# A change to a kernel

A Trainium2 kernel in raw Bass. Each change is traced through the code before it is run; then its result is given, and at the end why.

## The inputs

From the reference program:

~~~python
D_MODEL = 2048
BATCH = 1
SEQ = 256
DEPTH = 1
HEAD_DIM = 128
N_ATTN_HEADS = 8
ATTN_WIDTH = N_ATTN_HEADS * HEAD_DIM
N_CONV_GROUPS = 8
CONV_CH = N_CONV_GROUPS * HEAD_DIM
MIX_WIDTH = ATTN_WIDTH + CONV_CH
IN_COLS = 3 * ATTN_WIDTH + 2 * CONV_CH
CONV_K = 31
MOBA_BLOCK = 256
MOBA_TOPK = 3
Q_CHUNK = 128
D_FF = -(-8 * D_MODEL // (3 * 256)) * 256
N_MOD = 6
RMS_EPS = 1e-6
LN_EPS = 1e-5
NEG_INF = -1e30
CTX_LEN = 256
GRID_W = 64
N_MIXERS = 3
MIXER_NA = 0
MIXER_GMLP = 1
MIXER_CONV = 2
NA_HEADS = 16
HEAD_DIM_2 = D_MODEL // NA_HEADS
WIN_H = 8
WIN_W = 16
QROWS = 2
GM_WIDTH = 2 * D_MODEL
GM_GROUPS = 16
GM_GROUP_DIM = GM_WIDTH // GM_GROUPS
GM_CHUNK = 128
FFN_DIM = 5504
EPS = 1e-6
_drawn_inputs = setup_inputs
def setup_inputs(seed=0):
    out = dict(first_inputs(seed))
    for name, value in second_inputs(seed + 1).items():
        if name != "x":
            out[name + "_2"] = value
    return out
def setup_inputs(seed=0):
    import zlib
    import numpy as np
    out = dict(_drawn_inputs(seed))
    spreads = {}
    factors = {'mix_pre_g': 8.0,
     'mix_post_g': 8.0,
     'conv_b': 5.942,
     'conv_ln_g': 8.0,
     'conv_ln_b': 8.0,
     'ffn_pre_g': 7.252,
     'ffn_post_g': 8.0,
     'norm_mix_g_2': 8.0,
     'b_ada_2': 3.362,
     'na_q_g_2': 8.0,
     'na_k_g_2': 8.0,
     'na_rpb_2': 8.0,
     'ffn_conv_b_2': 42.974,
     'norm_ffn_g_2': 8.0}
    for name, (base, spread) in spreads.items():
        noise = np.random.default_rng([zlib.crc32(name.encode()), seed]).standard_normal(out[name].shape)
        drawn = base * np.exp(spread * noise) if base else spread * noise
        out[name] = __import__('jax').numpy.asarray(drawn.astype(out[name].dtype))
    for name, factor in factors.items():
        out[name] = (out[name] * factor).astype(out[name].dtype)
    return out
~~~

## The kernel

This version passes the check below. Parts that the changes do not touch are left out, as marked.

~~~python
from contextlib import ExitStack
import concourse.bass as bass
from concourse import mybir
F32 = mybir.dt.float32
F32R = mybir.dt.float32r
ALU = mybir.AluOpType
ACT = mybir.ActivationFunctionType
AX = mybir.AxisListType.X
P = 128
D = 2048
KD = D // P
SEQ = 256
NT = SEQ // P
HD = 128
C = 512
GH = C // HD
TILE = 1024
RING = 4
CT = KD * C // TILE
H1 = 8
TAPS = 31
FF1 = 5632
FF2 = 5504
NCH = FF1 // C
TAILC = FF2 - (NCH - 1) * C
# ... lines 26 to 38 left out
T_FF1 = T_OUT1 + 2 * KD
T_DOWN1 = T_FF1 + 2 * NCH * CT
T_QKV2 = T_DOWN1 + 2 * (FF1 // P)
T_OUT2 = T_QKV2 + 12 * CT
T_FF2 = T_OUT2 + 2 * KD
T_DOWN2 = T_FF2 + 2 * NCH * CT
T_END = T_DOWN2 + 2 * (FF2 // P)
UNITS = 2 * KD
def program(nc, ins, out):
    ctx = ExitStack()
    with ctx:
        names = [0]
        base = -(-nc.sbuf_base // 64) * 64
        def at(name, shape, offset, dt=F32):
            return nc.alloc_sbuf_tensor_at(name, shape, dt, offset=base + offset)
        KB = 1024
        x = at("x", [P, NT, D], 0)
        tmp = at("tmp", [P, D], 16 * KB)
        nat_a = at("nat_a", [P, NT, C], 16 * KB)
        nat_b = at("nat_b", [P, NT, C], 20 * KB)
        prob = at("prob", [P, 2, C], 20 * KB)
        prob_1 = at("prob_1", [P, 4, SEQ], 20 * KB)
        h_hi = at("h_hi", [P, KD, SEQ], 24 * KB, F32R)
        h_lo = at("h_lo", [P, KD, SEQ], 40 * KB, F32R)
        junk = at("junk", [P, D], 40 * KB)
        raw = at("raw", [P, RING, TILE], 56 * KB)
        w_hi = at("w_hi", [P, RING, TILE], 72 * KB, F32R)
        w_lo = at("w_lo", [P, RING, TILE], 88 * KB, F32R)
        ada = at("ada", [P, 2, TILE], 104 * KB)
        acc0 = at("acc0", [P, D], 112 * KB)
        acc1 = at("acc1", [P, D], 120 * KB)
        ff = at("ff", [P, 48, SEQ], 128 * KB)
# ... lines 71 to 83 left out
        E = 176 * KB
# ... lines 85 to 90 left out
        ctx_n = [at("ctx_n0", [P, D], E + 8 * KB), at("ctx_n1", [P, D], E - 4 * KB)]
        post1 = at("post1", [P, D], 160 * KB)
        post2 = at("post2", [P, D], E + 8 * KB)
# ... lines 94 to 101 stand in the diff
        out_bufs = (at("gy_o", [P, NT, TILE], 144 * KB), at("scr_o", [P, NT, TILE], 168 * KB))
        down_bufs = (at("gy_d", [P, NT, TILE], 32 * KB), at("scr_d", [P, NT, TILE], 48 * KB))
        h_f = at("h_f", [P, 2, C], E + 20 * KB)
# ... lines 105 to 116 left out
        ident = at("ident", [P, P], S0)
# ... lines 118 to 120 left out
        fcw = at("fcw", [P, 4, 86], S0 + 1664)
# ... lines 122 to 124 left out
        stat = at("stat", [P, 64], S0 + 4704)
# ... lines 126 to 129 left out
        ps = ctx.enter_context(nc.psum_tensor("ps", [P, 8, C], F32))
# ... lines 131 to 135 left out
        def sem(name):
            return ctx.enter_context(nc.semaphore(name))
        raw_landed = [sem(f"raw_landed{i}") for i in range(RING)]
        hi_ready = sem("hi_ready")
        lo_ready = sem("lo_ready")
        tile_used = sem("tile_used")
# ... lines 142 to 151 left out
        ada_used = sem("ada_used")
# ... lines 153 to 165 left out
        tr_free = [sem(f"tr_free{i}") for i in range(2)]
        pair_free = [sem(f"pair_free{i}") for i in range(3)]
# ... lines 168 to 194 left out
        fhi_ready = sem("fhi_ready")
        flo_ready = sem("flo_ready")
# ... lines 197 to 202 stand in the diff
        M, m = {}, 0
        for name, n in (("vec", 2), ("start", 8), ("a_g1", 4), ("a_sh2", 2), ("att1a", 4), ("a_sh2b", 2),
                        ("ln", 1), ("att1", 4), ("a_sc2", 1), ("x2", 4), ("a_g2", 2),
                        ("b_sh1", 2), ("b_sc1", 2), ("lat", 4), ("ctx", 4), ("b_g1", 2),
                        ("qkv2", 14), ("b_sh2", 1), ("qkv2b", 10), ("att2", 4), ("b_sc2", 1), ("x7", 4),
                        ("b_g2", 2), ("end", 0)):
            M[name] = m
# ... lines 210 to 216 stand in the diff
        ORDER1 = [*range(GH), *range(H1, KD), *range(GH, H1)]
        ORDER2 = list(range(KD))
        BESIDE = 3
        PH_OUT1, PH_DOWN1, PH_OUT2, PH_DOWN2 = range(4)
# ... lines 221 to 309 left out
                def one(i, j):
                    if j < CT:
                        tile_cols(T0 + CT + i * (2 * CT), j, w_u, j, off + i * C)
                    else:
                        tile_cols(T0 + CT + i * (2 * CT), j, w_g, j - CT, i * C + C)
# ... lines 315 to 518 left out
        def _(act):
# ... lines 520 to 529 left out
            def chunk_wait(T, j):
                act.wait_ge(tile_used, T + (j + RING))
# ... lines 532 to 561 left out
            def first_chunk(T, n0, m_, idx, extra=lambda n: None):
                modulated(n0, m_, 0, idx)
                for n in range(CT):
                    if n < 3:
                        modulated(n0, m_, n + 1, idx)
                    extra(n)
                    hi(T, n + 3)
# ... lines 569 to 676 left out
            def stage_hi(dst, k):
                act.activation(dst, ff[:, bass.ds(k, 1), :].rearrange("p o n -> p (o n)"), ACT.Copy).then_inc(fhi_ready, 1)
# ... lines 679 to 733 left out
            for i in range(2):
# ... lines 735 to 751 left out
                for n in range(2 * CT, 3 * CT):
                    if i == 1 and n == 3 * CT - 1:
                        act.wait_ge(dev_ready, 1)
                        act.activation(tmp[:, :], ff[:, 8:16, :].rearrange("p g n -> p (g n)"), ACT.Square).then_inc(sq_ready, 1)
                    mixer_hi(T + n + 3)
                    conv_products(conv_rounds(n))
                chunk_wait(T, 3 * CT)
# ... lines 759 to 769 left out
                act.activation(rstd_ln[:, :], ps[:, 7, 0:SEQ], ACT.Sqrt, bias=eps_ln[:, :]).then_inc(tr_free[1], 1)
# ... lines 771 to 773 left out
                for g in range(H1):
                    act.activation(ff[:, 8 + g, :], ff[:, 8 + g, :], ACT.Silu,
                                   scale=cvec[:, H1 + g:H1 + g + 1], bias=cvec[:, 2 * H1 + g:2 * H1 + g + 1])\
                        .then_inc(silu_done, 1)
                act.wait_ge(silu_done, H1)
                attention(PER_GROUP, M["att1"], NT, lambda h: slice(GH + h, GH + h + 1),
                          lambda u: out_tile(T_OUT1, ORDER1, BESIDE + 1 + u), tight=True)
            act.wait_ge(o_used, UNITS1)
# ... lines 782 to 797 stand in the diff
                        stage_hi(f_hi[:, j, :], i * RING + j)
                for m in range(RING * a, RING * b):
                    one(m, m % K)
                    if m == K + RING:
                        half_stats(norm, phase)
                        late()
                with act.Fori(b, 2 * K // RING) as i:
                    for j in range(RING):
                        hi(T0 + i * RING, j)
                        stage_hi(f_hi[:, j, :], i * RING + (j - K))
                for m in range(2 * K // RING * RING, 2 * K):
                    one(m, m - K)
            def gate_act():
# ... lines 811 to 816 stand in the diff
            with act.Fori(0, NCH - 1) as i:
# ... lines 818 to 836 stand in the diff
                T = T_QKV2 + i * (3 * CT)
                Mb = i * 7 + (M["qkv2"] + shift)
                SQ = i * 3 + 1
                def squares(b, n):
# ... lines 841 to 843 left out
                    act.activation(stat[:, 16:24], stat[:, 8:16], ACT.Sqrt, scale=1.0 / HD,
                                   bias=eps_rms[:, :]).then_inc(head_std, 1)
                def transposed(dst, m_, at_):
                    for b in range(2):
                        act.wait_ge(tr_done[b], m_ + 1)
                        act.activation(dst[:, 2 * b:2 * b + 2, at_:at_ + SEQ],
                                       ps[:, 6 + b, :].rearrange("p (g n) -> p g n", g=2), ACT.Copy).then_inc(tr_free[b], 1)
                chunk_wait(T, CT)
# ... lines 852 to 856 left out
                chunk_wait(T, 2 * CT)
# ... lines 858 to 864 left out
                chunk_wait(T, 3 * CT)
                for half, b in ((0, 2), (1, 0)):
                    for t in range(NT):
                        s = act.activation(v_n[:, NT * half + t, :], ps[:, 2 * b + t, :], ACT.Copy)
                    s.then_inc(pair_free[b], 1)
# ... lines 870 to 880 left out
            attention(3 * PER_GROUP + UNITS1, M["att2"], 2 * NT, lambda h: slice(3 * GH + h, 3 * GH + h + 1),
                      lambda u: out_tile(T_OUT2, ORDER2, BESIDE + 1 + u), tight=True)
            act.wait_ge(o_used, UNITS1 + 32)
# ... lines 884 to 922 stand in the diff
            def link(ins_, off=0):
                steps[0] += 1
                ins_.then_inc(dve_step, 1)
                dve.wait_ge(dve_step, off + steps[0])
            def lo(T, j):
                s = j % RING
                dve.wait_ge(hi_ready, T + (j + 1))
                dve.tensor_tensor(w_lo[:, s, :], raw[:, s, :], w_hi[:, s, :].bitcast(F32), ALU.subtract).then_inc(lo_ready, 1)
            def unit(n, k, half, vec, acc, then_ctx=None):
                dve.wait_ge(ada_landed[half], n * 8 + (16 - 8 * half - 40 * UNITS))
                dve.wait_ge(ada_used, n + 1)
# ... lines 934 to 940 left out
                ins_.then_inc(ada_used, 1)
            def scale_unit(u):
                dve.wait_ge(scale_landed[u % 2], 16 * (u // 2 + 1))
                dve.wait_ge(ada_used, UNITS * 4 + u + 1)
                a = acc1[:, u % 2 * TILE:(u % 2 + 1) * TILE]
                dve.scalar_tensor_tensor(out=a, in0=ada[:, u % 2, :], scalar=cact[:, u // 2:u // 2 + 1], in1=a,
                                         op0=ALU.mult, op1=ALU.add).then_inc(ada_used, 1)
            def clear(acc):
                dve.memset(acc[:, :], 0.0).then_inc(acc_clear, 1)
            def shift_cols(M_, idx):
                for b in range(2):
                    dve.wait_ge(tr_done[b], M_ + 1)
                    dve.tensor_copy(cols[:, idx, 8 * b:8 * b + 8], ps[:, 6 + b, 0:8]).then_inc(tr_free[b], 1)
# ... lines 954 to 959 left out
            def gate_rows(M_, post=None):
                for c in range(4):
                    b = c % 2
                    dve.wait_ge(tr_done[b], M_ + c // 2 + 1)
                    dst = acc0[:, c * C:(c + 1) * C]
                    if post is not None:
                        ins_ = dve.tensor_tensor(dst, ps[:, 6 + b, :], post[:, c * C:(c + 1) * C], ALU.mult)
                    else:
                        ins_ = dve.tensor_copy(dst, ps[:, 6 + b, :])
                    ins_.then_inc(tr_free[b], 1)
# ... lines 970 to 987 left out
            def first_chunk(T, n0, m_, units, extra=lambda n: None):
                split(n0, m_, 0, h_hi, h_lo)
                for n in range(CT):
                    if n < 3:
                        split(n0, m_, n + 1, h_hi, h_lo)
                    extra(n)
                    lo(T, n + 3)
                    units(n)
# ... lines 996 to 1159 left out
                def beside(u):
                    mixer_lo(T + 3 * CT + u + 3)
                    conv_sums(conv_rounds(u))
                    conv_taps()
# ... lines 1164 to 1166 left out
            def stage_lo(F, lo_, hi_, k):
                dve.wait_ge(fhi_ready, F + 1)
                dve.tensor_tensor(lo_, ff[:, bass.ds(k, 1), :].rearrange("p o n -> p (o n)"), hi_.bitcast(F32),
                                  ALU.subtract).then_inc(flo_ready, 1)
# ... lines 1171 to 1223 left out
            dve.wait_ge(tr_free[1], M["ln"] + 1)
            link(dve.reciprocal(rstd_ln[:, :], rstd_ln[:, :]))
            dve.tensor_tensor(cv, cv, rstd_ln[:, :].unsqueeze(1).to_broadcast([P, H1, SEQ]), ALU.mult).then_inc(ln_ready, 1)
# ... lines 1227 to 1238 left out
            def gate_up_1(start, end, units):
                with dve.Fori(start, end) as i:
# ... lines 1241 to 1245 left out
                    for n in range(CT, 2 * CT):
                        lo(T, n + 3)
                        units(i, n)
# ... lines 1249 to 1258 stand in the diff
            def u_g2(i, n):
                for u in range(n * 12 // 16, (n + 1) * 12 // 16):
                    unit(i * 12 + (UNITS * 5 + u), i * 6 + u // 2, u % 2, 0, acc0)
# ... lines 1262 to 1285 left out
            def u_sc1(i, n):
                if n % 2 == 1:
                    u = n // 2
# ... lines 1289 to 1305 stand in the diff
                            down_tile(T0, F0, m, m % K)
                            if m == K + RING + 1:
                                half_gated(norm, phase, down_bufs)
                            middle(m)
                    with dve.Fori(start, end) as i:
                        for j in range(RING):
                            down_tile(T0, F0, j, i * RING + (j - start // b * K), i)
                            units(i, j)
                for m in range(2 * K // RING * RING, 2 * K):
                    down_tile(T0, F0, m, m - K)
# ... lines 1316 to 1355 left out
            def qkv2(i, looped, shift=0, sec=0, following=True):
# ... lines 1357 to 1407 left out
            boundary(12, PH_OUT2, T_FF2, out_bufs, False)
            first_chunk(T_FF2, 32, M["x7"], lambda n: None)
# ... lines 1410 to 1454 stand in the diff
                            times_gate(i, GH)
                        units(i, n - CT)
                    assert steps[0] - before == S
                steps[0] += (end - start - 1) * S
                off[0] = 0
            def u_g2b(i, n):
                if n % 2 == 0:
# ... lines 1462 to 1488 stand in the diff
                if not (isinstance(m_, int) and m_ == 0):
                    pe.wait_ge(tr_free[b], m_)
            def chunk_tile(T, j0, j, targets, width=C):
                s = (j0 + j) % RING
                pe.wait_ge(lo_ready, T + (j0 + j + 1 + RING))
                for (hi_, lo_, pair, use) in targets:
                    if j == 0:
                        pe.wait_ge(pair_free[pair], use + 1)
                    for kk in range(2):
                        k = 2 * j + kk
                        wh = w_hi[:, s, kk * width:(kk + 1) * width]
                        wl = w_lo[:, s, kk * width:(kk + 1) * width]
                        for t in range(NT):
                            o = ps[:, 2 * pair + t, 0:width]
                            a = slice(t * P, (t + 1) * P)
                            pe.matmul(o, hi_[:, k, a], wh, start=(k == 0), stop=False)
                            pe.matmul(o, hi_[:, k, a], wl, start=False, stop=False)
                            mm = pe.matmul(o, lo_[:, k, a], wh, start=False, stop=(k == KD - 1))
                mm.then_inc(tile_used, 1)
            def chunk(T, j0, targets, width=C, middle=None):
                for j in range(CT):
                    if j == 4 and middle is not None:
                        middle()
                    chunk_tile(T, j0, j, targets, width)
            def columns_tile(T, j0, j, pair, use, width=C):
                s = (j0 + j) % RING
                pe.wait_ge(lo_ready, T + (j0 + j + 1 + RING))
                if j == 0:
                    pe.wait_ge(pair_free[pair], use + 1)
                for kk in range(2):
                    k = 2 * j + kk
                    for g in range(width // P):
                        o = ps[:, 2 * pair + g // 2, g % 2 * SEQ:(g % 2 + 1) * SEQ]
                        a = slice(kk * width + g * P, kk * width + (g + 1) * P)
                        pe.matmul(o, w_hi[:, s, a], h_hi[:, k, :], start=(k == 0 and g % 2 == 0), stop=False)
                        pe.matmul(o, w_hi[:, s, a], h_lo[:, k, :], start=False, stop=False)
# ... lines 1525 to 1533 stand in the diff
                    for g in range(2 * b, min(2 * b + 2, groups)):
                        for t in range(NT):
                            mm = pe.transpose(ps[:, 6 + b, (g % 2 * NT + t) * P:(g % 2 * NT + t + 1) * P],
                                              src[:, t, g * P:(g + 1) * P], ident[:, :])
                    mm.then_inc(tr_done[b], 1)
            def sum_columns(acc, m_, bank=6):
                for b in range(2):
                    bank_free(b, m_)
                    for k in range(8):
                        kk = 8 * b + k
                        mm = pe.matmul(ps[:, bank + b, k:k + 1], acc[:, kk * P:(kk + 1) * P], ones[:, 0:1],
                                       start=True, stop=True)
                    mm.then_inc(tr_done[b], 1)
            def sum_rows(m_, acc=acc0):
                for c in range(4):
                    b = c % 2
                    bank_free(b, m_ + c // 2)
                    pe.matmul(ps[:, 6 + b, :], ones[:, :], acc[:, c * C:(c + 1) * C], start=True, stop=True)\
                        .then_inc(tr_done[b], 1)
            def scaled_rows(src, slot, m_, e, xn):
                for o in range(NT):
# ... lines 1555 to 1557 left out
                    for k in range(4):
                        kk = 4 * e + k
                        mm = pe.matmul(ps[:, 6 + t, k * P:(k + 1) * P], src(t)[:, kk * P:(kk + 1) * P],
                                       diag[:, slot + t, :], start=True, stop=True)
                    mm.then_inc(tr_done[t], 1)
            def first_chunk(T, tile, m_, xn, n0, extra=lambda j: None):
                rows = lambda e: scaled_rows(lambda t: x[:, t, :], 0, m_, e, xn)
                rows(0)
                rows(1)
                for j in range(CT):
                    if j == 1 or j == 3:
                        rows(2 + j // 2)
                    extra(j)
                    if j % 2 == 0:
                        pe.wait_ge(hlo_ready, n0 + j + 2)
                    tile(T, 0, j)
            lat = (h_hi, h_lo)
# ... lines 1575 to 1663 left out
            def attention(U, Mb, nkt, first, beside, tight=False):
# ... lines 1665 to 1668 left out
                def values(u):
# ... lines 1670 to 1674 left out
                    for k in range(nkt):
                        o = ps[:, 3 if tight else 2 + u % 2, 0:P]
                        mm = pe.matmul(o, (v_1 if nkt == NT else v_n)[:, k, u // 2 * HD:(u // 2 + 1) * HD],
# ... lines 1678 to 1685 left out
                for u in range(PER_GROUP):
# ... lines 1687 to 1695 left out
                    for k in range(nkt):
                        mm = pe.transpose(ps[:, 6 + u % 2, k * P:(k + 1) * P], prob_of(u, nkt)[:, k * P:(k + 1) * P],
                                          ident[:, :])
                    mm.then_inc(tr_done[u % 2], 1)
# ... lines 1700 to 1704 left out
            for i in range(2):
                T = T_QKV1 + i * (3 * CT)
                def conv_mean():
                    if i == 1:
# ... lines 1709 to 1711 left out
                        for g in range(H1):
                            mm = pe.matmul(ps[:, 6, 0:SEQ], mean1[:, :], ff[:, H1 + g, :], start=(g == 0), stop=(g == H1 - 1))
                        mm.then_inc(tr_done[0], 1)
                def qkv_written():
                    pe.wait_ge(pair_free[2], i + (USE2["q1"] + 2))
                    pe.wait_ge(pair_free[0], i + (USE0["k1"] + 2))
                    pe.wait_ge(pair_free[1], i + (USE1["v1"] + 2))
# ... lines 1719 to 1726 left out
            pe.wait_ge(sq_ready, 1)
            bank_free(1, M["ln"])
# ... lines 1729 to 1736 stand in the diff
                        wh, wl = w_hi[:, s, c * C:(c + 1) * C], w_lo[:, s, c * C:(c + 1) * C]
                        pe.matmul(o, fh[:, a], wh, start=first, stop=False)
                        pe.matmul(o, fh[:, a], wl, start=False, stop=False)
                        mm = pe.matmul(o, fl[:, a], wh, start=False, stop=last)
                return mm
            def last_rows(T, operands):
                for t in (1, 0):
                    for j in range(RING):
                        fh, fl, F = operands(j)
                        if t:
                            pe.wait_ge(flo_ready, F + 1)
                            pe.wait_ge(lo_ready, T + (j + 1 + RING))
                        mm = row_product(T, (T + j) % RING, fh, fl, 1, False, j == RING - 1, (t,))
                        if t == 0:
                            mm.then_inc(tile_used, 1)
                    if t:
                        mm.then_inc(later_done, 1)
            def out_operands(F0, m):
                return o_hi[:, m % KD, :], o_lo[:, m % KD, :], F0 + m % KD
            def out_tile(T0, F0, m):
                fh, fl, F = out_operands(F0, m)
                pe.wait_ge(flo_ready, F + 1)
                pe.wait_ge(lo_ready, T0 + (m + 1 + RING))
                row_product(T0, m % RING, fh, fl, m // KD, m % KD == 0, m % KD == KD - 1, range(NT)).then_inc(tile_used, 1)
            def out_first(T0, F0, uses):
                for p_, u in uses:
                    pe.wait_ge(pair_free[p_], u + 1)
                for m in range(BESIDE):
                    out_tile(T0, F0, m)
            def out_rest(T0, F0, m_, late=lambda: None):
                for m in range(BESIDE + PER_GROUP, 2 * KD - RING):
                    if m == KD:
                        for b in range(2):
                            pe.wait_ge(tr_free[b], m_)
# ... lines 1771 to 1776 left out
            def second_scale():
                pe.wait_ge(half_read, 2)
                pe.wait_ge(half_squares, 2)
# ... lines 1780 to 1791 stand in the diff
            gate_up_1(3, 7)
            pe.wait_ge(ada_used, 2 + 7 * UNITS)
# ... lines 1794 to 1817 stand in the diff
                    with pe.Fori(start, end) as i:
                        for j in range(RING):
                            down_tile(T0, F0, K, j, start // b, i)
                    after()
                for m in range((2 * K - RING) // RING * RING, 2 * K - RING):
# ... lines 1823 to 1836 stand in the diff
                        lambda j: ctx_rows(j - 5) if j >= 5 else None)
            ctx_rows(3)
            pe.wait_ge(hlo_ready, 32)
            pe.wait_ge(ada_used, 2 + 9 * UNITS)
            sum_rows(M["b_g1"], acc1)
            def qkv2(i, shift=0, following=True):
                T = T_QKV2 + i * (3 * CT)
                Mb = i * 7 + (M["qkv2"] + shift)
                def q_columns():
                    pe.wait_ge(pair_free[2], i * 2 + (USE2["qkv2"] + 2))
                    to_columns(nat_a, Mb)
                def k_columns():
                    pe.wait_ge(pair_free[0], i * 2 + (USE0["qkv2"] + 2))
                    to_columns(nat_b, Mb + 1)
                    pe.wait_ge(pair_free[1], i + (USE1["kc2"] + 2))
                    to_columns(nat_a, Mb + 2)
                def v_written():
                    pe.wait_ge(pair_free[2], i * 2 + (USE2["qkv2"] + 3))
                    pe.wait_ge(pair_free[0], i * 2 + (USE0["qkv2"] + 3))
                chunk(T, CT, [(*lat, 0, i * 2 + USE0["qkv2"]), (*con, 1, i + USE1["kc2"])], middle=q_columns)
                chunk(T, 2 * CT, [(*lat, 2, i * 2 + (USE2["qkv2"] + 1)), (*con, 0, i * 2 + (USE0["qkv2"] + 1))],
                      middle=k_columns)
                if following:
                    attention(i * PER_GROUP + UNITS1, Mb + 3, 2 * NT, v_written,
                              lambda u: chunk_tile(T, 3 * CT, u, [(*lat, 2, i * 2 + (USE2["qkv2"] + 2))]))
# ... lines 1862 to 1865 left out
            pe.wait_ge(ada_used, 2 + 10 * UNITS)
# ... lines 1867 to 1869 left out
            out_first(T_OUT2, F_OUT2, ())
            attention(3 * PER_GROUP + UNITS1, M["att2"], 2 * NT, none, lambda u: out_tile(T_OUT2, F_OUT2, BESIDE + u), tight=True)
# ... lines 1872 to 1893 stand in the diff
        "norm_ffn_g_2", "w_ada_2", "b_ada_2", "na_w_qkv_2", "na_q_g_2", "na_k_g_2", "na_rpb_2", "na_w_o_2",
        "ffn_w_up_2", "ffn_conv_w_2", "ffn_conv_b_2", "ffn_w_down_2"]
# ... lines 1896 to 1909 left out
~~~

## The check

Each version is built for the chip and then run in the instruction-level simulator with its race detector on. The run must end, and the outputs must be finite and agree with the reference within bounds. A version can fail by a data race, a semaphore race, a deadlock, NaN or inf, wrong values, a read of memory that it has not written, or a refusal by the build. The simulator fills memory that was never written with NaN and refuses most reads of bytes that still belong to an earlier tile.

## Change 1, to the kernel above

~~~diff
--- before.py
+++ after.py
@@ -94,8 +94,11 @@
         sig = at("sig", [P, NT, C], E)
         conv_t = at("conv_t", [P, GH, SEQ], E + 8 * KB)
         gate_t = at("gate_t", [P, GH, SEQ], E + 12 * KB)
-        f_hi = at("f_hi", [P, RING, SEQ], 24 * KB, F32R)
-        f_lo = at("f_lo", [P, RING, SEQ], 28 * KB, F32R)
+        f_hi = at("f_hi", [P, RING, SEQ], E + 16 * KB, F32R)
+        f_lo = at("f_lo", [P, RING, SEQ], E + 20 * KB, F32R)
+        h_both = at("h_both", [P, 2, KD, SEQ], 24 * KB, F32R)
+        u_tok = at("u_tok", [P, NT, C], E + 4 * KB)
+        z_of = (at("z_gate", [P, GH, SEQ], E), at("z_up", [P, GH, SEQ], E + 4 * KB))
         o_hi = at("o_hi", [P, KD, SEQ], 24 * KB, F32R)
         o_lo = at("o_lo", [P, KD, SEQ], 40 * KB, F32R)
         junk_h = at("junk_h", [P, TILE], E + 4 * KB)
@@ -197,6 +200,8 @@
         cv_ready = sem("cv_ready")
         taps_ready = sem("taps_ready")
         ff_ready = sem("ff_ready")
+        ut_done = sem("ut_done")
+        zlo_ready = sem("zlo_ready")
         x_ready = sem("x_ready")
         dve_step = sem("dve_step")
         act_step = sem("act_step")
@@ -210,7 +215,7 @@
             m += n
         USE0 = {"a0": 0, "k1": 1, "gate1": 3, "qkv2": 3 + NCH, "gate2": 11 + NCH}
         USE1 = {"g": 0, "v1": 2, "up1": 4, "kc2": 4 + NCH, "up2": 8 + NCH}
-        USE2 = {"a1": 0, "q1": 1, "qkv2": 3}
+        USE2 = {"a1": 0, "q1": 1, "ff1": 3, "qkv2": 3 + NCH}
         F_OUT1, F_DOWN1 = 0, KD
         F_OUT2 = F_DOWN1 + 2 * (FF1 // P)
         F_DOWN2 = F_OUT2 + KD
@@ -782,16 +787,14 @@
             out_rest(T_OUT1, ORDER1, True, PH_OUT1)
             boundary(2, PH_OUT1, T_FF1, True)
             first_chunk(T_FF1, 8, M["x2"], 2)
-            def down_phase(T0, F0, K, norm, phase, after_first=lambda: None, late=lambda: None):
+            FIRST_ROWS = (2, 3, 4)
+            def down_phase(T0, F0, K, norm, phase, after_first, late=lambda: None):
                 a, b = down_parts(K)
                 def one(m, k):
                     hi(T0, m)
                     stage_hi(f_hi[:, m % RING, :], k)
-                act.wait_ge(tile_used, T0 + RING)
-                for m in range(3):
-                    stage_hi(f_hi[:, m, :], m)
+                one(3, 3)
                 after_first()
-                one(3, 3)
                 with act.Fori(1, a) as i:
                     for j in range(RING):
                         hi(T0 + i * RING, j)
@@ -811,6 +814,10 @@
                 for t in range(NT):
                     s = act.activation(sig[:, t, :], ps[:, t, :], ACT.Silu)
                 s.then_inc(pair_free[0], 1)
+            def columns_of_u(i, bank):
+                act.wait_ge(ut_done, i + 2)
+                act.activation(ff[:, bass.ds(i * GH, GH), :], ps[:, bank:bank + 2, :].rearrange("p b (g n) -> p (b g) n", g=2),
+                               ACT.Copy).then_inc(pair_free[2], 1)
             chunk_wait(T_FF1, CT)
             gate_act()
             act.dma_start(post2[:, :], ins["ffn_post_g"][0:1, :].to_broadcast([P, D])).then_inc(post_landed, 16)
@@ -818,19 +825,27 @@
                 T = T_FF1 + CT + i * (2 * CT)
                 for n in range(2 * CT):
                     hi(T, n + 3)
+                    if n == CT + 5:
+                        columns_of_u(i, 4)
                 chunk_wait(T, 2 * CT)
                 act.wait_ge(pair_free[1], i + (USE1["up1"] + 2))
                 gate_act()
             T = T_FF1 + CT + (NCH - 1) * 2 * CT
+            act.wait_ge(pair_free[2], USE2["ff1"] + NCH)
             for n in range(CT):
                 hi(T, n + 3)
+                if n in FIRST_ROWS:
+                    stage_hi(f_hi[:, FIRST_ROWS.index(n), :], FIRST_ROWS.index(n))
             act.wait_ge(pair_free[1], USE1["up1"] + NCH + 1)
             for t in range(NT):
                 act.dma_start(ctx_n[t][:, :], ins["ctx_2"][0, t * P:(t + 1) * P, :]).then_inc(ctx_landed, 16)
             def ctx_stats():
                 row_squares(2, ctx_n[1][:, :], 6, (ctx_landed, 16 * NT))
                 row_squares(3, ctx_n[0][:, :], 7)
-            down_phase(T_DOWN1, F_DOWN1, FF1 // P, True, PH_DOWN1, late=ctx_stats)
+            def last_u():
+                columns_of_u(NCH - 1, 6)
+                act.wait_ge(pair_free[2], USE2["ff1"] + NCH + 1)
+            down_phase(T_DOWN1, F_DOWN1, FF1 // P, True, PH_DOWN1, last_u, ctx_stats)
             boundary(8, PH_DOWN1, T_QKV2, True)
             first_chunk(T_QKV2, 16, M["lat"], 4, lambda n: modulated(24, M["ctx"], n - 4, 6) if n >= 4 else None)
             def qkv2(i, shift=0, following=True):
@@ -884,39 +899,53 @@
             out_rest(T_OUT2, ORDER2, False, PH_OUT2)
             boundary(12, PH_OUT2, T_FF2, False)
             first_chunk(T_FF2, 32, M["x7"], 8)
+            def z_low(pair, T, groups):
+                chunk_wait(T, (pair + 1) * CT)
+                act.activation(z_of[pair][:, 0:groups, :], ps[:, 4 * pair:4 * pair + groups, SEQ:2 * SEQ], ACT.Copy)\
+                    .then_inc(zlo_ready, 1)
             def middle_tap(pair, col, groups):
-                for b in range(2):
-                    for g in range(2 * b, min(2 * b + 2, groups)):
-                        act.activation(conv_t[:, g, :], ps[:, 2 * pair + b, g % 2 * SEQ:(g % 2 + 1) * SEQ], ACT.Identity,
-                                       scale=fcw[:, 1, bass.ds(col + g, 1)],
-                                       bias=fcw[:, 3, bass.ds(col + g, 1)]).then_inc(cv_ready, 1)
+                for g in range(groups):
+                    act.activation(conv_t[:, g, :], z_of[pair][:, g, :], ACT.Identity,
+                                   scale=fcw[:, 1, bass.ds(col + g, 1)],
+                                   bias=fcw[:, 3, bass.ds(col + g, 1)]).then_inc(cv_ready, 1)
             def gate_silu(done, groups):
                 for b in range(2):
                     act.wait_ge(taps_ready, done + (b + 1))
                     act.activation(gate_t[:, 2 * b:min(2 * b + 2, groups), :],
                                    conv_t[:, 2 * b:min(2 * b + 2, groups), :], ACT.Silu).then_inc(sig_ready, 1)
             UC = FF2 // P
-            def gate_2(i, T, groups):
+            def gate_2(i, T, groups, beside=lambda n: None):
+                z_low(0, T, groups)
                 for n in range(CT, 2 * CT):
                     hi(T, n + 3)
                     if n == CT:
                         act.wait_ge(ff_ready, i * 2 + 1)
+                        act.wait_ge(pair_free[0], i + (USE0["gate2"] + 2))
                         middle_tap(0, i * GH, groups)
                     if n == CT + 3:
                         gate_silu(i * 4, groups)
+                    beside(n - CT)
             with act.Fori(0, NCH - 1) as i:
                 T = T_FF2 + i * (2 * CT)
                 gate_2(i, T, GH)
+                z_low(1, T, GH)
                 for n in range(2 * CT, 3 * CT):
                     hi(T, n + 3)
                     if n == 2 * CT:
+                        act.wait_ge(pair_free[1], i + (USE1["up2"] + 2))
                         middle_tap(1, i * GH + UC, GH)
             T = T_FF2 + (NCH - 1) * 2 * CT
-            gate_2(NCH - 1, T, TAILC // P)
-            chunk_wait(T, 2 * CT)
-            middle_tap(1, GH * (NCH - 1) + UC, TAILC // P)
-            act.wait_ge(ff_ready, 2 * NCH + 1)
-            down_phase(T_DOWN2, F_DOWN2, FF2 // P, None, PH_DOWN2)
+            def first_rows(n):
+                if n - 3 in FIRST_ROWS:
+                    m = FIRST_ROWS.index(n - 3)
+                    stage_hi(f_hi[:, m, :], m)
+            gate_2(NCH - 1, T, TAILC // P, first_rows)
+            z_low(1, T, TAILC // P)
+            def last_taps():
+                act.wait_ge(pair_free[1], USE1["up2"] + NCH + 1)
+                middle_tap(1, GH * (NCH - 1) + UC, TAILC // P)
+                act.wait_ge(ff_ready, 2 * NCH + 1)
+            down_phase(T_DOWN2, F_DOWN2, FF2 // P, None, PH_DOWN2, last_taps)
         @block.vector
         def _(dve):
             steps = [0]
@@ -1249,10 +1278,9 @@
             def up_act(i):
                 dve.wait_ge(tile_used, T_FF1 + 2 * CT + RING + i * (2 * CT))
                 dve.wait_ge(pair_free[0], i + (USE0["gate1"] + 2))
-                for b in range(2):
-                    s = dve.tensor_tensor(ff[:, bass.ds(i * GH + 2 * b, 2), :],
-                                          ps[:, 2 + b, :].rearrange("p (g n) -> p g n", g=2),
-                                          sig[:, b, :].rearrange("p (g n) -> p g n", g=2), ALU.mult)
+                dve.wait_ge(ut_done, i + 1)
+                for t in range(NT):
+                    s = dve.tensor_tensor(u_tok[:, t, :], ps[:, 2 + t, :], sig[:, t, :], ALU.mult)
                 s.then_inc(pair_free[1], 1)
             clear(acc0)
             dve.wait_ge(acc_bias[0], 16)
@@ -1289,17 +1317,22 @@
                     unit(i * 8 + (UNITS * 7 + u - 56), i * 4 + (u // 2 - 28), u % 2, 1, acc1, tmp)
             gate_up_1(7, NCH - 1, u_sc1)
             T = T_FF1 + CT + (NCH - 1) * 2 * CT
+            FIRST_ROWS = (2, 3, 4)
+            def first_row(n, F0):
+                if n in FIRST_ROWS:
+                    m = FIRST_ROWS.index(n)
+                    stage_lo(F0 + m, f_lo[:, m, :], f_hi[:, m, :], m)
             for n in range(CT):
                 lo(T, n + 3)
+                first_row(n, F_DOWN1)
             up_act(NCH - 1)
             def down_tile(T0, F0, m, k, i=0):
                 lo(T0 + i * RING, m)
                 stage_lo(F0 + m + i * RING, f_lo[:, m % RING, :], f_hi[:, m % RING, :], k)
-            def down_phase(T0, F0, K, loops, norm, phase, middle=lambda m: None):
+            def down_phase(T0, F0, K, loops, norm, phase, middle=lambda m: None, after_first=lambda: None):
                 a, b = down_parts(K)
-                for m in range(3):
-                    stage_lo(F0 + m, f_lo[:, m, :], f_hi[:, m, :], m)
                 down_tile(T0, F0, 3, 3)
+                after_first()
                 for start, end, units in loops:
                     if start == b:
                         for m in range(RING * a, RING * b):
@@ -1410,45 +1443,50 @@
             clear(acc0)
             dve.wait_ge(acc_bias[0], 32)
             dve.tensor_copy(stat[:, 62:63], stat[:, 63:64]).then_inc(ff_ready, 1)
+            def z_sum(pair, i, groups=GH):
+                dve.wait_ge(zlo_ready, 2 * i + (pair + 1))
+                z = z_of[pair][:, 0:groups, :]
+                dve.tensor_tensor(z, ps[:, 4 * pair:4 * pair + groups, 0:SEQ], z, ALU.add).then_inc(pair_free[pair], 1)
             def outer_taps(pair, done, col, groups, CV, bs=(0, 1)):
                 for b in bs:
                     gs = range(2 * b, min(2 * b + 2, groups))
                     dve.wait_ge(cv_ready, CV + gs[-1] + 1)
                     for g in gs:
-                        z = ps[:, 2 * pair + b, g % 2 * SEQ:(g % 2 + 1) * SEQ]
+                        z = z_of[pair][:, g, :]
                         y = conv_t[:, g, 1:SEQ]
                         s = dve.scalar_tensor_tensor(out=y, in0=z[:, 0:SEQ - 1], scalar=fcw[:, 0, bass.ds(col + g, 1)],
                                                      in1=y, op0=ALU.mult, op1=ALU.add)
                     link(s, off[0])
                     for g in gs:
-                        z = ps[:, 2 * pair + b, g % 2 * SEQ:(g % 2 + 1) * SEQ]
+                        z = z_of[pair][:, g, :]
                         y = conv_t[:, g, 0:SEQ - 1]
                         s = dve.scalar_tensor_tensor(out=y, in0=z[:, 1:SEQ], scalar=fcw[:, 2, bass.ds(col + g, 1)],
                                                      in1=y, op0=ALU.mult, op1=ALU.add)
                     s.then_inc(taps_ready, 1)
-                if 1 not in bs:
-                    return
-                dve.wait_ge(taps_ready, done + 2)
-                dve.tensor_copy(stat[:, 62:63], stat[:, 63:64]).then_inc(pair_free[pair], 1)
             def times_gate(i, groups):
+                dve.wait_ge(taps_ready, i * 4 + 4)
                 for b in range(2):
                     n = min(2, groups - 2 * b)
                     dve.wait_ge(sig_ready, i * 2 + (b + 1))
                     dve.tensor_tensor(ff[:, bass.ds(i * GH + 2 * b, n), :], conv_t[:, 2 * b:2 * b + n, :],
                                       gate_t[:, 2 * b:2 * b + n, :], ALU.mult).then_inc(ff_ready, 1)
-            def gate_up_2(start, end, units):
+            def gate_up_2(start, end, units, late=lambda: None):
                 S = 4
                 with dve.Fori(start, end) as i:
                     off[0] = (i - start) * S
                     before = steps[0]
                     T = T_FF2 + i * (2 * CT)
+                    z_sum(0, i)
                     for n in range(CT, 2 * CT):
                         lo(T, n + 3)
                         if n - CT in (0, 2):
                             outer_taps(0, i * 4, i * GH, GH, i * (2 * GH), ((n - CT) // 2,))
                         units(i, n - CT)
+                    z_sum(1, i)
                     for n in range(2 * CT, 3 * CT):
                         lo(T, n + 3)
+                        if n == 2 * CT + 5:
+                            late()
                         if n - 2 * CT in (0, 2):
                             outer_taps(1, i * 4 + 2, i * GH + FF2 // P, GH, i * (2 * GH) + GH, ((n - 2 * CT) // 2,))
                         if n == 2 * CT + 4:
@@ -1462,27 +1500,32 @@
                     u = n // 2
                     unit(i * 8 + (UNITS * 11 + u), i * 4 + u // 2, u % 2, 1, acc0)
             gate_up_2(0, 4, u_g2b)
-            gate_rows(M["b_g2"])
-            gate_up_2(4, NCH - 1, lambda i, n: None)
+            gate_up_2(4, 5, lambda i, n: None, lambda: gate_rows(M["b_g2"]))
+            gate_up_2(5, NCH - 1, lambda i, n: None)
             i = NCH - 1
             T = T_FF2 + i * 2 * CT
+            z_sum(0, i, TAILC // P)
             for n in range(CT, 2 * CT):
                 lo(T, n + 3)
                 if n == CT:
                     outer_taps(0, i * 4, i * GH, TAILC // P, i * 2 * GH)
-            outer_taps(1, i * 4 + 2, i * GH + FF2 // P, TAILC // P, i * 2 * GH + TAILC // P)
-            times_gate(i, TAILC // P)
+                first_row(n - CT, F_DOWN2)
+            z_sum(1, i, TAILC // P)
+            def last_taps():
+                outer_taps(1, i * 4 + 2, i * GH + FF2 // P, TAILC // P, i * 2 * GH + TAILC // P)
+                times_gate(i, TAILC // P)
+                dve.wait_ge(ff_ready, 2 * NCH + 1)
             K = FF2 // P
-            dve.wait_ge(ff_ready, 2 * NCH + 1)
             a, b = down_parts(K)
             down_phase(T_DOWN2, F_DOWN2, K, [(1, a, lambda i, j: None), (b, 2 * K // RING, lambda i, j: None)],
-                       False, PH_DOWN2)
+                       False, PH_DOWN2, after_first=last_taps)
             boundary(14, PH_DOWN2, T_END, down_bufs, False)
         @block.tensor
         def _(pe):
             pe.sem_inc(lo_ready, RING)
             pe.sem_inc(tile_used, RING)
             pe.sem_inc(ada_used, 2 + 4 * UNITS)
+            pe.sem_inc(ut_done, 1)
             for s in pair_free:
                 pe.sem_inc(s, 1)
             def bank_free(b, m_):
@@ -1525,9 +1568,25 @@
                         mm = pe.matmul(o, w_lo[:, s, a], h_hi[:, k, :], start=False,
                                        stop=(k == KD - 1 and (g % 2 == 1 or g == width // P - 1)))
                 mm.then_inc(tile_used, 1)
-            def columns_chunk(T, j0, pair, use, width=C):
+            def wide_tile(T, j0, j, part, use, width=C):
+                s = (j0 + j) % RING
+                pe.wait_ge(lo_ready, T + (j0 + j + 1 + RING))
+                if j == 0:
+                    pe.wait_ge(pair_free[part], use + 1)
+                for kk in range(2):
+                    k = 2 * j + kk
+                    for g in range(width // P):
+                        a = slice(kk * width + g * P, kk * width + (g + 1) * P)
+                        pe.matmul(ps[:, 4 * part + g, :].rearrange("p (a n) -> p a n", a=2), w_hi[:, s, a],
+                                  h_both[:, :, k, :], start=(k == 0), stop=False)
+                        mm = pe.matmul(ps[:, 4 * part + g, 0:SEQ], w_lo[:, s, a], h_hi[:, k, :], start=False,
+                                       stop=(k == KD - 1))
+                mm.then_inc(tile_used, 1)
+            def wide_chunk(T, j0, part, use, width=C, middle=None):
                 for j in range(CT):
-                    columns_tile(T, j0, j, pair, use, width)
+                    if j == 4 and middle is not None:
+                        middle()
+                    wide_tile(T, j0, j, part, use, width)
             def to_columns(src, m_, groups=GH):
                 for b in range(2):
                     bank_free(b, m_)
@@ -1729,8 +1788,10 @@
             for g in range(H1):
                 mm = pe.matmul(ps[:, 7, 0:SEQ], mean1[:, :], tmp[:, g * SEQ:(g + 1) * SEQ], start=(g == 0), stop=(g == H1 - 1))
             mm.then_inc(tr_done[1], 1)
-            def row_product(T, s, fh, fl, half, first, last, ts):
+            def row_product(T, s, fh, fl, half, first, last, ts, hold=None):
                 for t in ts:
+                    if hold is not None:
+                        pe.wait_ge(pair_free[hold[t][0]], hold[t][1] + 1)
                     a = slice(t * P, (t + 1) * P)
                     for c in range(2):
                         o = ps[:, 4 * t + 2 * half + c, :]
@@ -1780,12 +1841,22 @@
                 pe.wait_ge(ada_used, 2 + 5 * UNITS)
                 sum_columns(acc1, M["a_sc2"], 4)
             out_rest(T_OUT1, F_OUT1, M["a_sc2"], second_scale)
-            first_chunk(T_FF1, lambda *a: columns_tile(*a, 0, USE0["gate1"]), M["x2"], 2, 8)
+            first_chunk(T_FF1, lambda *a: chunk_tile(*a, [(*lat, 0, USE0["gate1"])]), M["x2"], 2, 8)
+            def columns_of_u(i, bank):
+                pe.wait_ge(pair_free[1], i + (USE1["up1"] + 2))
+                for g in range(GH):
+                    for t in range(NT):
+                        mm = pe.transpose(ps[:, bank + g // 2, (g % 2 * NT + t) * P:(g % 2 * NT + t + 1) * P],
+                                          u_tok[:, t, g * P:(g + 1) * P], ident[:, :])
+                mm.then_inc(ut_done, 1)
             def gate_up_1(start_, end):
                 with pe.Fori(start_, end) as i:
                     T = T_FF1 + CT + i * (2 * CT)
-                    columns_chunk(T, 0, 1, i + USE1["up1"])
-                    columns_chunk(T, CT, 0, i + (USE0["gate1"] + 1))
+                    def middle():
+                        pe.wait_ge(pair_free[2], i + (USE2["ff1"] + 1))
+                        columns_of_u(i, 4)
+                    chunk(T, 0, [(*lat, 1, i + USE1["up1"])])
+                    chunk(T, CT, [(*lat, 0, i + (USE0["gate1"] + 1))], middle=middle)
             gate_up_1(0, 3)
             pe.wait_ge(ada_used, 2 + 6 * UNITS)
             sum_rows(M["a_g2"])
@@ -1794,24 +1865,24 @@
             sum_columns(acc1, M["b_sh1"])
             sum_columns(tmp, M["b_sh1"] + 1)
             gate_up_1(7, NCH - 1)
-            columns_chunk(T_FF1 + CT + (NCH - 1) * 2 * CT, 0, 1, USE1["up1"] + NCH - 1)
-            def down_tile(T0, F0, K, m, half, i=0):
+            chunk(T_FF1 + CT + (NCH - 1) * 2 * CT, 0, [(*lat, 1, USE1["up1"] + NCH - 1)])
+            def down_tile(T0, F0, K, m, half, i=0, hold=None):
                 j = m % RING
                 pe.wait_ge(flo_ready, F0 + m + 1 + i * RING)
                 pe.wait_ge(lo_ready, T0 + (m + 1 + RING) + i * RING)
                 row_product(T0, j, f_hi[:, j, :], f_lo[:, j, :], half, isinstance(i, int) and m in (0, K),
-                            isinstance(i, int) and m == K - 1, range(NT)).then_inc(tile_used, 1)
-            def down_phase(T0, F0, K, m_, uses, ends):
+                            isinstance(i, int) and m == K - 1, range(NT), hold).then_inc(tile_used, 1)
+            def down_phase(T0, F0, K, m_, first, second, ends, beside=lambda: None):
                 b = -(-(K + 1) // RING)
-                for p_ in (0, 2):
-                    pe.wait_ge(pair_free[p_], uses[p_] + 1)
                 for m in range(RING):
-                    down_tile(T0, F0, K, m, 0)
+                    down_tile(T0, F0, K, m, 0, hold=first if m == 0 else None)
+                    if m == 2:
+                        beside()
                 for start, end, after in ends:
                     if start == b:
                         for m in range(RING * ((K - 1) // RING), RING * b):
                             if m == K:
-                                pe.wait_ge(pair_free[1], uses[1] + 1)
+                                pe.wait_ge(pair_free[second[0]], second[1] + 1)
                                 for bank in range(2):
                                     pe.wait_ge(tr_free[bank], m_)
                             down_tile(T0, F0, K, m, m // K)
@@ -1823,14 +1894,21 @@
                     down_tile(T0, F0, K, m, 1)
                 m = 2 * K - RING
                 last_rows(T0 + m, lambda j: (f_hi[:, (m + j) % RING, :], f_lo[:, (m + j) % RING, :], F0 + m + j))
+            def last_u():
+                for b in range(2):
+                    bank_free(b, M["b_sc1"])
+                columns_of_u(NCH - 1, 6)
             def first_scale():
                 pe.wait_ge(ada_used, 2 + 8 * UNITS)
+                pe.wait_ge(pair_free[2], USE2["ff1"] + NCH + 1)
                 sum_columns(acc1, M["b_sc1"])
                 sum_columns(tmp, M["b_sc1"] + 1)
             none = lambda: None
             K = FF1 // P
-            down_phase(T_DOWN1, F_DOWN1, K, M["lat"], (USE0["gate1"] + NCH, USE1["up1"] + NCH, 3),
-                       [(1, 5, first_scale), (5, (K - 1) // RING, none), (-(-(K + 1) // RING), (2 * K - RING) // RING, none)])
+            down_phase(T_DOWN1, F_DOWN1, K, M["lat"], ((0, USE0["gate1"] + NCH), (2, USE2["ff1"] + NCH - 1)),
+                       (1, USE1["up1"] + NCH),
+                       [(1, 5, first_scale), (5, (K - 1) // RING, none), (-(-(K + 1) // RING), (2 * K - RING) // RING, none)],
+                       last_u)
             def ctx_rows(e):
                 scaled_rows(lambda t: ctx_n[t], 2, M["ctx"], e, 4)
             first_chunk(T_QKV2, lambda *a: chunk_tile(*a, [(*lat, 2, USE2["qkv2"])]), M["lat"], 6, 16,
@@ -1872,22 +1950,26 @@
             pe.wait_ge(ada_used, 2 + 11 * UNITS)
             sum_columns(acc1, M["b_sc2"])
             out_rest(T_OUT2, F_OUT2, M["x7"])
-            first_chunk(T_FF2, lambda *a: columns_tile(*a, 0, USE0["gate2"]), M["x7"], 8, 32)
-            for start_, end in ((0, 4), (4, NCH - 2)):
+            first_chunk(T_FF2, lambda *a: wide_tile(*a, 0, USE0["gate2"]), M["x7"], 8, 32)
+            def second_gate(i):
+                pe.wait_ge(ada_used, 2 + 12 * UNITS)
+                pe.wait_ge(pair_free[1], i + (USE1["up2"] + 2))
+                sum_rows(M["b_g2"])
+            for start_, end in ((0, 4), (4, 5), (5, NCH - 2)):
                 with pe.Fori(start_, end) as i:
                     T = T_FF2 + CT + i * (2 * CT)
-                    columns_chunk(T, 0, 1, i + USE1["up2"])
-                    columns_chunk(T, CT, 0, i + (USE0["gate2"] + 1))
-                if end == 4:
-                    pe.wait_ge(ada_used, 2 + 12 * UNITS)
-                    sum_rows(M["b_g2"])
+                    if start_ == 5:
+                        for b in range(2):
+                            pe.wait_ge(tr_free[b], M["end"])
+                    wide_chunk(T, 0, 1, i + USE1["up2"])
+                    wide_chunk(T, CT, 0, i + (USE0["gate2"] + 1), middle=(lambda: second_gate(4)) if start_ == 4 else None)
             i = NCH - 2
             T = T_FF2 + CT + i * 2 * CT
-            columns_chunk(T, 0, 1, i + USE1["up2"])
-            columns_chunk(T, CT, 0, i + USE0["gate2"] + 1, TAILC)
-            columns_chunk(T + 2 * CT, 0, 1, i + 1 + USE1["up2"], TAILC)
+            wide_chunk(T, 0, 1, i + USE1["up2"])
+            wide_chunk(T, CT, 0, i + USE0["gate2"] + 1, TAILC)
+            wide_chunk(T + 2 * CT, 0, 1, i + 1 + USE1["up2"], TAILC)
             K = FF2 // P
-            down_phase(T_DOWN2, F_DOWN2, K, M["end"], (USE0["gate2"] + NCH, USE1["up2"] + NCH, USE2["qkv2"] + 8),
+            down_phase(T_DOWN2, F_DOWN2, K, M["end"], ((0, USE0["gate2"] + NCH), (1, USE1["up2"] + NCH)), (1, USE1["up2"] + NCH),
                        [(1, (K - 1) // RING, none), (-(-(K + 1) // RING), (2 * K - RING) // RING, none)])
 _INS = ["x", "c", "ada_w", "ada_b", "mix_pre_g", "mix_post_g", "w_in", "conv_w", "conv_b", "conv_ln_g", "conv_ln_b",
         "w_out", "ffn_pre_g", "ffn_post_g", "w_gate", "w_up", "w_down", "c_2", "ctx_2", "c_ctx_2", "norm_mix_g_2",
~~~

### Trace

1. The diff, in order.
- Buffers: `f_hi`/`f_lo` move to E+16 KB and E+20 KB. `h_both` aliases `h_hi`/`h_lo` (24 to 56 KB). `u_tok` is at E+4 KB, `z_of` at E and E+4 KB.
- Semaphores: `ut_done`, `zlo_ready`. `USE2` gains "ff1": 3 and moves "qkv2" to 3+NCH.
- ACT: first rows are staged early; `columns_of_u` copies banks 4,5 (last time 6,7) to `ff`; `z_low` copies PSUM upper halves; taps read `z_of`.
- DVE: `up_act` writes `u_tok`; `z_sum` is added; `times_gate` waits on `taps_ready`; `gate_rows(M["b_g2"])` moves into the loop trip i=4 as `late`, at `n == 2 * CT + 5`.
- PE: FF1 becomes token-major `chunk` plus transposes. FF2 becomes `wide_tile` (banks 0-3 and 4-7). `down_phase` uses `hold`. `sum_rows(M["b_g2"])` moves into the middle of a gate chunk as `second_gate`.

2. Bytes. `f_hi` and `f_lo` are 4·256·4 = 4 KB each, E+16 to E+24. `f_lo` shares bytes with `h_f`. Are both live at once? The use of `h_f` is left out, so only its address is visible. `sig` (E to E+4), `u_tok` (E+4 to E+8), `post2` and `ctx_n[0]` (E+8 to E+16) do not meet `f_hi`. `ctx_n[1]` starts at E-4 = 172 KB, and 44 rows of `ff` end at 128+44 = 172 KB, so those do not meet either.

3. FF1 counts. `pair_free[2]` stands at 4 after uses 0, 1, 2 and the initial 1. `columns_of_u(i)` on PE waits i+4, and ACT adds one each. Before the last chunk ACT waits 3+NCH = 14, reached after ten copies (4+10). The last copy gives 15, and "qkv2" waits 3+NCH+1 = 15. `ut_done` begins at 1: `up_act(0)` waits 1, `up_act(10)` waits 11, and ACT waits i+2. These agree.

4. Can FF1's middle transposes block the ring? PE before tile j=4 of the gate chunk waits `pair_free[1]` for `up_act(i)`, whose waits are the finished up chunk, `gate_act(i)` and the prior transposes. ACT's `columns_of_u(i, 4)` at `n == CT + 5` comes after `hi(T, CT+8)`, but nothing PE does between j=4 and the chunk's end waits for that copy. The next wait on it is a chunk pair later. No cycle. The transposes place column (g%2·2+t)·128, which matches `"p b (g n) -> p (b g) n"`.

5. DOWN1. `row_product` half 0 uses banks 0,1 (pair 0) and 4,5 (pair 2), both held at m=0. `last_u` writes banks 6,7 after m=2; `first_scale` waits `pair_free[2]` at 15 before using them again. PE tiles 0 to 2 need rows staged in the last chunk at n=2,3,4, with ACT and DVE at the same n. Closed by `stage_hi(f_hi[:, FIRST_ROWS.index(n), :], FIRST_ROWS.index(n))`.

6. FF2 arithmetic. `h_both[:, :, k, :]` is 2×256 = 512 moving columns into one bank, within the one-bank limit the Trainium skill gives for a matmul output. The k=0 matmul with start covers all 512 columns, and the `w_lo` product adds to columns 0 to 255. `z_low` copies the upper half; `z_sum` adds the lower half with one PSUM operand, as the skill requires on VectorE. It waits `zlo_ready` at 2i+pair+1, so ACT and DVE do not meet in a bank.

7. Reuse of `z_of`, `conv_t`. `z_low(0)` of trip i+1 follows `gate_silu(i*4)`, which waits for both outer taps of the gate. `z_low(1)` follows the `ff_ready` wait of `middle_tap(0)`, hence `times_gate(i-1)`. `outer_taps` reads `z` only after `cv_ready`, itself behind `pair_free[pair]` from `z_sum`. Ordered. `S = 4` still matches two `link` calls per pair.

8. Tail rows of FF2. DVE at n-CT=2 waits for row 0, which ACT stages at n-CT=5 after `hi(T, CT+8)`, in the slot of tile CT+4. DVE made `lo` of CT+4 at n-CT=1, so PE can use it. Rows 1 and 2 need tiles CT+5 and CT+6, whose `lo` comes at n-CT=2 and 3, before each wait. No cycle here.

9. `second_gate(4)`. With i=4, PE has T = T_FF2+9·CT and runs `wide_chunk(T, CT, 0, ..., middle=...)`. `middle()` runs before j=4, which is tile T_FF2+10·CT+4. With CT=8 that is T_FF2+84. Tiles up to T_FF2+83 have been issued; T_FF2+84 has not.
`sum_rows` does four products over two banks: c=0 and c=1 with `bank_free(b, m_)`, then c=2 with `bank_free(0, m_+1)`. That waits `tr_free[0]` at M["b_g2"]+1. Which instruction raises it? `gate_rows`, at its first `ins_.then_inc(tr_free[b], 1)`, on DVE.

10. When does DVE reach `gate_rows`? In trip i=4, T = T_FF2+64, and the loop body does `lo(T, n + 3)` first and only then `if n == 2 * CT + 5: late()`. At n=21 that is `lo(T, 24)`, tile T_FF2+88. `lo` waits `hi_ready` for that tile.
ACT must first do `hi(T, 24)` at its own n=21. With `RING = 4`, relative tile 88 mod 4 = 0 and tile 84 mod 4 = 0 are the same slot of `w_hi`. The body of `hi` is left out, but a correct ring cannot overwrite tile 84 before PE has read it; the matching form is a wait on `tile_used` for tile 84, as the initial `pe.sem_inc(tile_used, RING)` suggests.

11. Does anything break the circle? PE will not issue tile 84 until `sum_rows` returns; `sum_rows` needs `gate_rows`; `gate_rows` sits behind `lo` of tile 88; that needs `hi` of tile 88; that needs tile 84 used. At n=20 the last tile would be 87, in the slot of tile 83, which PE had already issued, so only the trip n=21 closes the loop. `times_gate` at n=20 needs only taps and SiLU, so DVE does reach n=21 and stops there. Did the old order have this? There PE placed `sum_rows` between chunks, and DVE came to `gate_rows` after a lookahead of only three tiles, so no.

12. Remaining: DOWN2 holds pair 0 at gate2+NCH+1 and pair 1 at up2+NCH+1, both raised by `z_sum`, and the last taps run after row 3 is staged. Those counts agree.

13. Weighing: every count checked agrees except the order in step 11. That circle among PE, DVE and ACT exists on every schedule, since each engine runs its queue in order. Forecast: the kernel stops in FF2 at trip i=4, PE waiting on `tr_free[0]`, DVE on `hi_ready`, ACT on `tile_used`.

Verdict before the run: it deadlocks (chance of passing: 5 in 100).

### Result

The version read memory that it had not written, or went out of bounds.

~~~text
RuntimeError: Attempt to read data for sbuf tensor h_both_92 (id: 49) accessed memory that's potentially conflicting with
  - h_hi_55 (line 53, 
~~~

## Trying a fix

The simulator refuses a read through `h_both_92` (id 49) because the bytes conflict with `h_hi_55`; line 53 belongs to `h_hi_55`, and the message is cut after it. Change 1 allocates `h_both` as a third tensor at 24 KB, 32 KB long, over `h_hi` and `h_lo`, 16 KB each. `split(n0, m_, 0, h_hi, h_lo)` prepares the data under the old names, and `wide_tile` then reads `h_both[:, :, k, :]`, a tensor nothing has written. A semaphore cannot cure that. One allocation must own both halves, with `h_hi` and `h_lo` as views of it, so writers and readers share it. No other printed new buffer is read under a name that did not write it. The patch also moves `late()` one tile earlier for the separate circle of steps 9 to 11, which this stop hid.

~~~diff
--- before.py
+++ after.py
@@ -59,6 +59,7 @@
         prob = at("prob", [P, 2, C], 20 * KB)
         prob_1 = at("prob_1", [P, 4, SEQ], 20 * KB)
-        h_hi = at("h_hi", [P, KD, SEQ], 24 * KB, F32R)
-        h_lo = at("h_lo", [P, KD, SEQ], 40 * KB, F32R)
+        h_both = at("h_both", [P, 2, KD, SEQ], 24 * KB, F32R)
+        h_hi = h_both[:, 0, :, :]
+        h_lo = h_both[:, 1, :, :]
         junk = at("junk", [P, D], 40 * KB)
         raw = at("raw", [P, RING, TILE], 56 * KB)
@@ -97,5 +98,4 @@
         f_hi = at("f_hi", [P, RING, SEQ], E + 16 * KB, F32R)
         f_lo = at("f_lo", [P, RING, SEQ], E + 20 * KB, F32R)
-        h_both = at("h_both", [P, 2, KD, SEQ], 24 * KB, F32R)
         u_tok = at("u_tok", [P, NT, C], E + 4 * KB)
         z_of = (at("z_gate", [P, GH, SEQ], E), at("z_up", [P, GH, SEQ], E + 4 * KB))
@@ -1486,5 +1486,5 @@
                     for n in range(2 * CT, 3 * CT):
                         lo(T, n + 3)
-                        if n == 2 * CT + 5:
+                        if n == 2 * CT + 4:
                             late()
                         if n - 2 * CT in (0, 2):
~~~

The views keep every address, and all accesses now name one tensor, so the refused read should go through. At `n == 2 * CT + 4` DVE has prepared tile 87, whose slot needs only tile 83, issued before `second_gate(4)`; `gate_rows` can then free both banks and PE continues to tile 84. The count `S` is unchanged. The main risks are a left-out line that needs `h_hi` as a whole tensor, and an ordering fault in the parts of FF2 or DOWN2 not yet reached. Chance of passing: 77 in 100.

The patched version passed the check.

The run shows that the shared allocation and views are accepted; it was not run on a chip. That hunk only quiets the check, since the program touches the same addresses as before, and it gives up nothing of the change. Moving `late()` breaks the circle of steps 9 to 11 by the code, with the gate rows copied one tile sooner, but no run tested either hunk alone. What the left-out parts of `hi` do rests on step 10's inference.

## Why change 1 failed

The rule comes from the stated check: most reads of bytes that still belong to another tensor are refused. Before the change `columns_tile` read `h_hi[:, k, :]` and `h_lo[:, k, :]` under the names that had been written. By the addresses in the code, a chip would read the right bytes here, so only the checker objects (not run on a chip).

The second fault has its own rule. An engine that waits for another in the middle of a chunk may depend only on work that the other can reach without the tile held back. In a ring of four, `lo` of a tile needs the tile four places earlier to be used, so DVE must reach `gate_rows` before its `lo` of tile T_FF2+88.

The trace in hindsight. Step 6 holds in what it states but stopped short. It took `h_both[:, :, k, :]`, checked its width, bank and start flags, and never asked who writes those bytes under that name. Step 1 had already recorded that `h_both` aliases `h_hi`/`h_lo`, so the refusal could be seen before the run.

Step 13 forecast the stop at the deadlock in trip i=4, which is false: the first `wide_tile` runs before trip 0, and its read is refused there.

The circle of steps 9 to 11 is likely real, but no run met it: the failing run stopped earlier, and the patched version does not have it.

Step 2 left out that `ctx_n[1]` (172 to 180 KB) covers `sig`. The wait `act.wait_ge(pair_free[1], USE1["up1"] + NCH + 1)` before the context DMAs closes that.

To carry over. When a change reads existing SBUF bytes through a newly allocated alias, check that the last write of those bytes before each read is under that same tensor name; for most reads, equal addresses and correct semaphores do not satisfy this checker. Rank several faults by the program point at which each is first reached.
